# A change to a kernel

A Trainium2 kernel in Tile. Each change is traced through the code before it is run; then its result is given, and at the end why.

## The inputs

From the reference program:

~~~python
D_MODEL = 2048
BATCH = 1
SEQ = 512
DEPTH = 1
CHUNK = 64
Q_BLOCK = 128
D_MIX = D_MODEL
HGRN_WIDTH = D_MIX // 2
HGRN_DK = 128
HGRN_HEADS = HGRN_WIDTH // HGRN_DK
HGRN_DV = HGRN_WIDTH // HGRN_HEADS
FOX_WIDTH = D_MIX - HGRN_WIDTH
FOX_HEAD_DIM = 128
FOX_HEADS = FOX_WIDTH // FOX_HEAD_DIM
D_FF = ((8 * D_MODEL // 3 + 255) // 256) * 256
CONV_WIDTH = 3
EPS = 1e-6
FOX_GATE_BIAS_OFFSET = 2.0
IN_SIZES = (HGRN_HEADS * HGRN_DK, HGRN_HEADS * HGRN_DK, HGRN_WIDTH, HGRN_WIDTH,
            FOX_WIDTH, FOX_WIDTH, FOX_WIDTH, FOX_HEADS)
D_IN = sum(IN_SIZES)
kernel_name = "hymba_hgrn2_fox_convffn_block"
_drawn_inputs = setup_inputs
def setup_inputs(seed: int = 0) -> dict:
    key = jax.random.key(seed)
    ks = jax.random.split(key, 16)
    nrm = lambda k, shape, s: jax.random.normal(k, shape, jnp.float32) * s
    return {
        'x': nrm(ks[0], (BATCH, SEQ, D_MODEL), 1.0),
        'norm1_gain': 1.0 + nrm(ks[1], (DEPTH, D_MODEL), 0.02),
        'w_in': nrm(ks[2], (DEPTH, D_MODEL, D_IN), D_MODEL ** -0.5),
        'hgrn_lb_param': nrm(ks[3], (DEPTH + 1, HGRN_HEADS * HGRN_DK), 0.5),
        'hgrn_norm_gain': 1.0 + nrm(ks[4], (DEPTH, HGRN_DV), 0.02),
        'fox_gate_bias': FOX_GATE_BIAS_OFFSET + nrm(ks[5], (DEPTH, FOX_HEADS), 0.1),
        'w_out': nrm(ks[6], (DEPTH, D_MIX, D_MODEL), D_MIX ** -0.5),
        'norm2_gain': 1.0 + nrm(ks[7], (DEPTH, D_MODEL), 0.02),
        'w_ffn_gate': nrm(ks[8], (DEPTH, D_MODEL, D_FF), D_MODEL ** -0.5),
        'w_ffn_up': nrm(ks[9], (DEPTH, D_MODEL, D_FF), D_MODEL ** -0.5),
        'ffn_conv_w': nrm(ks[10], (DEPTH, CONV_WIDTH, D_FF), CONV_WIDTH ** -0.5),
        'ffn_conv_b': nrm(ks[11], (DEPTH, D_FF), 0.02),
        'w_ffn_down': nrm(ks[12], (DEPTH, D_FF, D_MODEL), D_FF ** -0.5),
        'final_norm_gain': 1.0 + nrm(ks[13], (D_MODEL,), 0.02),
    }
def setup_inputs(seed=0):
    import zlib
    import numpy as np
    out = dict(_drawn_inputs(seed))
    spreads = {}
    factors = {'norm1_gain': 2.73,
     'hgrn_norm_gain': 6.597,
     'fox_gate_bias': 3.868,
     'norm2_gain': 4.107,
     'ffn_conv_b': 6.111,
     'final_norm_gain': 2.776}
    for name, (base, spread) in spreads.items():
        noise = np.random.default_rng([zlib.crc32(name.encode()), seed]).standard_normal(out[name].shape)
        drawn = base * np.exp(spread * noise) if base else spread * noise
        out[name] = __import__('jax').numpy.asarray(drawn.astype(out[name].dtype))
    for name, factor in factors.items():
        out[name] = (out[name] * factor).astype(out[name].dtype)
    return out
~~~

## The kernel

This version passes the check below. Parts that the changes do not touch are left out, as marked.

~~~python
from contextlib import ExitStack
import concourse.bass as bass
import concourse.tile as tile
from concourse import mybir
from concourse._compat import with_exitstack
from concourse.masks import make_identity
F32 = mybir.dt.float32
F32R = mybir.dt.float32r
I32 = mybir.dt.int32
AF = mybir.ActivationFunctionType
ALU = mybir.AluOpType
AX = mybir.AxisListType
P = 128
T = 512
D = 2048
KT = D // P
NH = 8
FF = 5632
NF = FF // P
GF = 11
NG = NF // GF
EPS = 1e-6
SCALE = 128.0**-0.5
NEG = -1.0e30
RAW = 1024
PIECE = 512
NLATE = 4
ND = KT - NLATE
WOPEN = 4
FBW = 40
AHEAD = 2
WARM = 10
NPIECE_A = 72 * KT * P // PIECE
NPIECE_D = NF * KT * P // PIECE
QH = T // 2
KP = KT // 2
FORM = KP * P
LEAD = 2
DMA_SUMS = True
EVEN = 376
EVEN_CM = 24
EVEN_SM = 40
C_G1, C_G2, C_G3 = 0, 16, 32
C_LB = 48
C_HG = 64
C_CW = 65
C_CB = C_CW + 3 * NF
C_FB = C_CB + NF
N_C = C_FB + 1
@with_exitstack
def tile_hymba_block(ctx: ExitStack, tc: tile.TileContext, xT, wst, wgu, wdn, wfb, consts, out, out_t):
    nc = tc.nc
    v, s, pe, gp = nc.vector, nc.scalar, nc.tensor, nc.gpsimd
    pools = {}
    def opened(name, bufs, side="left", **kw):
        cm = tc.tile_pool(name=name, bufs=bufs, side=side, reuse_waits="tile", **kw)
        pools[name] = (cm, cm.__enter__())
        return pools[name][1]
    def closed(*names):
        for name in names:
            pools.pop(name)[0].__exit__(None, None, None)
    cp = opened("cp", 1)
    sm = opened("sm", 2)
    ev = opened("ev", 1)
    ev.tile([P, EVEN_SM], F32, name="even_sm")
    mm = opened("mm", 4, space=bass.MemoryType.PSUM)
    mx = opened("mx", 4, space=bass.MemoryType.PSUM)
    pa = opened("pa", 32)
    wr = opened("wr", 2)
    wp = opened("wp", 4)
    even = opened("even", 1, "right")
    even.tile([P, EVEN], F32, name="even")
    cm = opened("cm", 1, "right")
    cm.tile([P, EVEN_CM], F32, name="even_cm")
    po = opened("po", 34, "right")
    px = opened("px", 16, "right")
    def A(dt=F32):
        return pa.tile([P, T], dt, name="at", tag="a")
    def O(dt=F32, shape=(P, T)):
        return po.tile(list(shape), dt, name="ot", tag="o")
    def X():
        return px.tile([P, T], F32, name="xt", tag="x")
    def MM():
        return mm.tile([P, T], F32, name="mmt", tag="mm")
    def MX():
        return mx.tile([P, T], F32, name="mxt", tag="mx")
    def f32(ap):
        return ap.bitcast(F32)
    con = cp.tile([P, N_C], F32, name="con")
    s.dma_start(out=con, in_=consts)
    ones = cp.tile([P, P], F32, name="ones")
    gp.memset(ones, 1.0)
    lead = sm.tile([P, 1], F32, name="lead")
    s.activation(lead, ones[:, 0:1], AF.Copy)
    warm = MX()
    for _ in range(WARM):
        pe.matmul(warm[:, 0:P], lhsT=ones, rhs=ones, start=True, stop=True)
    ident = cp.tile([P, P], F32, name="ident")
    make_identity(nc, ident)
    onesd = cm.tile([P, P], F32R, name="onesd")
    gp.memset(f32(onesd), 1.0 / P)
    epst = cp.tile([P, 1], F32, name="epst")
    gp.memset(epst, EPS)
    causal = cm.tile([P, P], F32, name="causal")
    gp.memset(causal, 1.0)
    gp.affine_select(out=causal, in_=causal, compare_op=ALU.is_ge, fill=0.0, base=0,
                     pattern=[[1, P]], channel_multiplier=-1)
    cmask = cm.tile([P, P], F32, name="cmask")
    gp.memset(cmask, 0.0)
    gp.affine_select(out=cmask, in_=cmask, compare_op=ALU.is_ge, fill=NEG, base=0,
                     pattern=[[-1, P]], channel_multiplier=1)
    class Stream:
        def __init__(self, src, npiece, wr, wp):
            self.src, self.npiece, self.wr, self.wp = src, npiece, wr, wp
            self.n = 0
            self.made = 0
            self.parts = {}
            self.pool = None
        def make(self):
            piece = self.made
            self.made += 1
            r, roff = divmod(piece * PIECE, RAW)
            if roff == 0:
                self.raw = self.wr.tile([P, RAW], F32, name="raw", tag="raw")
                width = PIECE if r == 0 else RAW
                for c in range(0, RAW, width):
                    nc.sync.dma_start(out=self.raw[:, c:c + width], in_=self.src[r, :, c:c + width])
            if self.pool is None:
                hi = self.wp.tile([P, PIECE], F32R, name="whi", tag="whi")
                lo = self.wp.tile([P, PIECE], F32R, name="wlo", tag="wlo")
            else:
                hi, lo = self.pool(F32R), self.pool(F32R)
            src = self.raw[:, roff:roff + PIECE]
            s.activation(hi, src, AF.Copy)
            v.tensor_tensor(lo, src, f32(hi), op=ALU.subtract)
            self.parts[piece] = (hi, lo)
        def piece(self, ahead):
            piece, off = divmod(self.n * P, PIECE)
            while self.made <= min(piece + ahead, self.npiece - 1):
                self.make()
            self.parts = {p: x for p, x in self.parts.items() if p >= piece}
            return *self.parts[piece], off
        def block(self, ahead=AHEAD):
            hi, lo, off = self.piece(ahead)
            self.n += 1
            return hi[:, off:off + P], lo[:, off:off + P]
        def four(self, ahead=AHEAD):
            hi, lo, _ = self.piece(ahead)
            self.n += 4
            return hi, lo
    ws = Stream(wst, NPIECE_A, wr, wp)
    side = []
    def run(e):
        while e[1] <= 0:
            n = next(e[0], None)
            if n is None:
                side.remove(e)
                break
            e[1] = n
    def start(gen):
        side.append([gen, 0])
        run(side[-1])
    def step():
        for e in list(side):
            e[1] -= 1
            run(e)
    def finish():
        while side:
            step()
    def mms(ps, blocks, hs, first=True, last=True, ts=slice(0, T)):
        n = len(blocks)
        for i, (k, a, b) in enumerate(blocks):
            xh, xl = hs[k]
            pe.matmul(ps, lhsT=a, rhs=xh[:, ts], start=(first and i == 0), stop=False)
            pe.matmul(ps, lhsT=a, rhs=xl[:, ts], start=False, stop=False)
            pe.matmul(ps, lhsT=b, rhs=xh[:, ts], start=False, stop=(last and i == n - 1))
    def unit(ps, ks, hs, first=True, last=True):
        for i, k in enumerate(ks):
            mms(ps, [(k, *ws.block())], hs, first and i == 0, last and i == len(ks) - 1)
            step()
    def split(src, new, scale=None):
        hi, lo = new(F32R), new(F32R)
        if scale is None:
            s.activation(hi, src, AF.Copy)
            v.tensor_tensor(lo, src, f32(hi), op=ALU.subtract)
        else:
            s.activation(hi, src, AF.Copy, scale=scale)
            v.scalar_tensor_tensor(lo, src, scale, f32(hi), op0=ALU.mult, op1=ALU.subtract)
        return hi, lo
    def square_acc(acc, src, first, eng=v):
        if first:
            s.activation(acc, src, AF.Square)
        else:
            sq = sm.tile([P, T], F32, name="sq", tag="sq")
            sq = sq[:, 0:src.shape[1]]
            s.activation(sq, src, AF.Square)
            eng.tensor_tensor(acc, acc, sq, op=ALU.add)
    def rms_stats(accs, put, gap=0):
        n = accs[0].shape[1]
        m = n // P
        if gap:
            yield gap
        st = MX()
        for i in range(m):
            for j, acc in enumerate(accs):
                pe.matmul(st[:, i:i + 1], lhsT=acc[:, i * P:(i + 1) * P], rhs=ones[:, 0:1],
                          start=(j == 0), stop=(j == len(accs) - 1))
        va = sm.tile([P, 4], F32, name="va")[:, 0:m]
        v.tensor_scalar(va, st[:, 0:m], 1.0 / D, EPS, op0=ALU.mult, op1=ALU.add)
        sd = sm.tile([P, 4], F32, name="sd")[:, 0:m]
        s.activation(sd, va, AF.Sqrt)
        r0 = sm.tile([P, 4], F32, name="r0")[:, 0:m]
        v.reciprocal(r0, sd)
        u = sm.tile([P, 4], F32, name="u")[:, 0:m]
        for i in range(m):
            r = r0[:, i:i + 1]
            v.tensor_scalar(u[:, i:i + 1], r, r, va[:, i:i + 1], op0=ALU.mult, op1=ALU.mult)
        v.tensor_scalar(u, u, -0.5, 1.5, op0=ALU.mult, op1=ALU.add)
        dg = sm.tile([P, T], F32, name="dg", tag="sq")[:, 0:n]
        for i in range(m):
            v.tensor_scalar(dg[:, i * P:(i + 1) * P], ident, u[:, i:i + 1], r0[:, i:i + 1],
                            op0=ALU.mult, op1=ALU.mult)
        if gap:
            yield gap
        bc = MX()
        pe.matmul(bc[:, 0:n], lhsT=ones, rhs=dg, start=True, stop=True)
        put(u, r0, bc[:, 0:n])
    hs = []
    acc1 = O()
    def load_x(k):
        xk = X()
        nc.sync.dma_start(out=xk, in_=xT[k * P:(k + 1) * P, :])
        hs.append(split(xk, A, con[:, C_G1 + k:C_G1 + k + 1]))
        return xk
    def v_unit(first=False):
        pss = [MM() for _ in range(4)]
        for k in range(KT):
            if first:
                before(k)
            hi, lo = ws.four(0 if first and k < 8 else AHEAD)
            xh, xl = hs[k]
            for i in range(4):
                ts = slice(i * P, (i + 1) * P)
                pe.matmul(pss[i], lhsT=xh[:, ts], rhs=hi, start=(k == 0), stop=False)
                pe.matmul(pss[i], lhsT=xl[:, ts], rhs=hi, start=False, stop=False)
                pe.matmul(pss[i], lhsT=xh[:, ts], rhs=lo, start=False, stop=(k == KT - 1))
                step()
            if first:
                after(k)
        return pss
    def v_out(pss):
        vt = []
        for i in range(4):
            t = X()
            if i % 2 == 0:
                s.activation(t, pss[i], AF.Copy, scale=rt1[:, i:i + 1])
            else:
                v.tensor_scalar_mul(t, pss[i], rt1[:, i:i + 1])
            vt.append(t)
        return vt
    def v_out_split(pss):
        vt = []
        for i in range(3):
            hi = px.tile([P, T], F32R, name="xt", tag="x")
            s.activation(hi, pss[i], AF.Copy, scale=rt1[:, i:i + 1])
            lo = px.tile([P, T], F32R, name="xt", tag="x")
            v.scalar_tensor_tensor(lo, pss[i], rt1[:, i:i + 1], f32(hi), op0=ALU.mult, op1=ALU.subtract)
            vt.append((hi, lo))
        t = X()
        v.tensor_scalar_mul(t, pss[3], rt1[:, 3:4])
        vt.append(t)
        return vt
    rt1 = cp.tile([P, 4], F32, name="rt1")
    R = cp.tile([P, T], F32, name="R", tag="R")
    def put1(u, r0, bc):
        v.tensor_tensor(rt1, u, r0, op=ALU.mult)
        s.activation(R, bc, AF.Copy)
    def before(k):
        for j in range(max(2 * k - 1, 0), min(2 * k + 1, KT)):
            xs.append(load_x(j))
        if k == 12:
            start(rms_stats([acc1], put1, 7))
    def after(k):
        for j in range(max(2 * k - 8, 0), min(2 * k - 6, KT)):
            square_acc(acc1, xs[j], j == 0, gp)
    xs = []
    vts = v_out(v_unit(True))
    lbp = con[:, C_LB:C_LB + 16].rearrange("p (r h) -> p r h", r=2)
    lmx = cp.tile([P, NH], F32, name="lmx")
    v.tensor_tensor(lmx, lbp[:, 0, :], lbp[:, 1, :], op=ALU.max)
    le = cp.tile([P, 2, NH], F32, name="le")
    for r in range(2):
        v.tensor_tensor(le[:, r, :], lbp[:, r, :], lmx, op=ALU.subtract)
    s.activation(le, le, AF.Exp)
    v.tensor_tensor(lmx, le[:, 0, :], le[:, 1, :], op=ALU.add)
    v.reciprocal(lmx, lmx)
    lb = cp.tile([P, NH], F32, name="lb")
    v.tensor_tensor(lb, le[:, 0, :], lmx, op=ALU.mult)
    lc = cp.tile([P, NH], F32, name="lc")
    v.tensor_tensor(lc, le[:, 1, :], lmx, op=ALU.mult)
    nlc = cp.tile([P, NH], F32, name="nlc")
    v.tensor_scalar_mul(nlc, lc, -1.0)
    fst = O()
    gp.memset(fst, 0.0)
    scl = {}
    for nm in ("qm", "qi", "km", "ke"):
        scl[nm] = [cm.tile([P, 4, 2], F32, name=f"s{nm}{b}") for b in range(2)]
        for b in range(2):
            gp.memset(scl[nm][b], 1.0)
    oo = {}
    def until(st, name):
        while name not in st:
            yield 1
    def project(st, name):
        ps = MM()
        unit(ps, range(KT), hs)
        st[name] = ps
    def hgrn_mix(h, vt, st):
        hd = h % 4
        vs = slice(hd * P, (hd + 1) * P)
        yield from until(st, "z")
        z = O()
        v.tensor_tensor(z, st["z"], R, op=ALU.mult)
# ... lines 324 to 336 left out
        ev = e.rearrange("p (c b t) -> p c b t", b=2, t=64)
# ... lines 338 to 344 left out
        v.tensor_tensor(z, z, ei, op=ALU.mult)
        def scaled(src, sc):
            t = O()
            v.tensor_tensor(t.rearrange("p (c b t) -> p c b t", b=2, t=64),
                            src.rearrange("p (c b t) -> p c b t", b=2, t=64),
                            sc.unsqueeze(3).broadcast_to([P, 4, 2, 64]), op=ALU.mult)
            return t
# ... lines 352 to 359 left out
        at = O()
# ... lines 361 to 377 left out
        for n, ts in ((P, slice(64, P)), (64, slice(0, 64))):
# ... lines 379 to 383 left out
        S = O()
# ... lines 385 to 397 left out
        parts = split(osq, O)
# ... lines 399 to 411 left out
    def hgrn_gate(st):
        yield from until(st, "g")
        g = O()
        v.tensor_tensor(g, st["g"], R, op=ALU.mult)
        sg = O()
        s.activation(sg, g, AF.Sigmoid)
        v.tensor_tensor(g, g, sg, op=ALU.mult)
        st["gate"] = g
    def hgrn(h, vt):
        st = {}
        start(hgrn_gate(st))
        start(hgrn_mix(h, vt, st))
        for name in "zqg":
            project(st, name)
    sel = cm.tile([FBW, NH], F32R, name="sel")
    cq = cm.tile([P, 4, NH], F32, name="cq")
    wfs, c2 = [], []
    def gate_weights():
        gp.memset(f32(sel), 0.0)
        s.activation(sel[0:NH], ident[0:NH, 0:NH], AF.Copy)
        s.activation(sel[32:FBW], ident[32:FBW, 32:FBW], AF.Copy)
        for i in range(2):
            raw = sm.tile([P, 8, NH], F32, name="wf")
            gp.dma_start(out=raw, in_=wfb[:, 8 * i:8 * i + 8])
            wf = O(F32R, (P, 8, FBW))
            gp.memset(f32(wf), 0.0)
            s.activation(wf[:, :, 0:NH], raw, AF.Copy)
            v.tensor_tensor(wf[:, :, 32:FBW], raw, f32(wf[:, :, 0:NH]), op=ALU.subtract)
            wfs.append(wf)
    def O8():
        return O(F32, (NH, T))
# ... lines 443 to 464 left out
        s2 = O8()
        v.tensor_tensor(s2, ex, ex, op=ALU.mult)
# ... lines 467 to 491 left out
    def gates():
        pf = MM()
        for k in range(KT):
            for i in range(2):
                pe.matmul(pf[0:FBW], lhsT=wfs[k // 8][:, k % 8], rhs=hs[k][i],
                          start=(k == 0 and i == 0), stop=(k == KT - 1 and i == 1))
        start(gates_mix(pf))
# ... lines 499 to 506 left out
    def fox_mix(h, vt, st):
# ... lines 508 to 523 left out
        last = sm.tile([P, P], F32, name="last")
        def scores(i):
# ... lines 526 to 535 left out
            nm = sm.tile([P, 1], F32, name="nm")
            v.reduce_max(nm, t[:, 0:n], axis=AX.X, negate=True)
            rs = sm.tile([P, 1], F32, name="rs")
# ... lines 539 to 556 left out
        ts = []
# ... lines 558 to 562 left out
        yield 7
        turn(3, ts[3])
        yield 5
        pout = MX()
        for j in range(3):
            hi, lo = vt[j]
            mms(pout[:, j * P:T], [(0, hi[:, vs], lo[:, vs])], [pts[j]], first=(j == 0), last=False,
                ts=slice(j * P, T))
        pe.matmul(pout[:, 3 * P:T], lhsT=vt[3][:, vs], rhs=last, start=False, stop=True)
        o = O()
        s.activation(o, pout, AF.Copy)
        oo[NH + h] = o
    def fox(h, vt):
        st = {}
        start(fox_mix(h, vt, st))
        for name in "kq":
            project(st, name)
    for half in range(2):
        vts = v_out_split(v_unit())
        for h in range(4 * half, 4 * half + 4):
            fox(h, vts)
    dr = opened("dr", 1, space=bass.MemoryType.DRAM)
    x1d = dr.tile([KT, P, T], F32, name="x1d")
    actd = dr.tile([NF, 2, P, T], F32, name="actd")
    os_ = {}
    pss = [MM() for _ in range(WOPEN)]
    for ps in pss:
        for k in range(KT - 1):
            if k not in os_:
                os_[k] = split(oo[k], A)
            unit(ps, [k], os_, first=(k == 0), last=False)
    finish()
    os_[KT - 1] = split(oo[KT - 1], A)
    closed("px", "po", "cm")
    tt = opened("tt", 1, "right")
    xr = opened("xr", 1, "right")
    NAMES = ("b11", "n2", "b21", "t3", "n1", "n4", "b22")
    forms = {n: [] for n in NAMES}
    acc2 = tt.tile([P, T], F32, name="acc2")
    def form_tiles(pool, name, j):
        return [pool.tile([P, QH], F32R, name=f"{name}{c}{j}") for c in "hl"]
    early = {(n, j): form_tiles(tt, n, j) for n in NAMES for j in range(KP - 1)}
    def form(name, j, src):
        hi, lo = early[name, j] if j < KP - 1 else form_tiles(tl, name, j)
        s.activation(hi, src, AF.Copy)
        v.tensor_tensor(lo, src, f32(hi), op=ALU.subtract)
        forms[name].append((hi, lo))
    def pair_forms(j, ha, hb):
        b11, b12, b21, b22 = ha[:, 0:QH], ha[:, QH:T], hb[:, 0:QH], hb[:, QH:T]
        def temp():
            return xr.tile([P, QH], F32, name="tq", tag="tq", bufs=2)
        form("b11", j, b11)
        n1, n2 = temp(), temp()
        v.tensor_tensor(n1, b11, b12, op=ALU.subtract)
        v.scalar_tensor_tensor(n2, n1, -1.0, b22, op0=ALU.mult, op1=ALU.subtract)
        form("n1", j, n1)
        form("n2", j, n2)
        form("b21", j, b21)
        v.tensor_tensor(n2, n2, b21, op=ALU.add)
        form("n4", j, n2)
        t3 = temp()
        v.tensor_tensor(t3, b22, b12, op=ALU.subtract)
        form("t3", j, t3)
        form("b22", j, b22)
    hg = []
    def x1_out(d, ps):
        t = xr.tile([P, T], F32, name="xr", tag="xr")
        gp.dma_start(out=t, in_=xT[d * P:(d + 1) * P, :])
        v.tensor_tensor(t, t, ps, op=ALU.add)
        nc.sync.dma_start(out=x1d[d], in_=t)
        square_acc(acc2, t, d == 0)
        g = xr.tile([P, T], F32, name="hg", tag="hg", bufs=2)
        s.activation(g, t, AF.Copy, scale=con[:, C_G2 + d:C_G2 + d + 1])
        hg.append(g)
        if d % 2 and d < KT - 1:
            pair_forms(d // 2, hg[d - 1], hg[d])
    for d, ps in enumerate(pss):
        unit(ps, [KT - 1], os_, first=False)
        x1_out(d, ps)
    for d in range(WOPEN, KT):
        ps = MM()
        unit(ps, range(KT), os_)
        x1_out(d, ps)
    closed("wp", "wr", "pa")
    wf = opened("wf", 8)
    tl = opened("tl", 1)
    pair_forms(KP - 1, hg[-2], hg[-1])
    closed("xr")
    R2 = cp.tile([P, T], F32, name="R2", tag="R")
    nR2 = tl.tile([P, T], F32, name="nR2")
    def put2(u, r0, bc):
        s.activation(R2, bc, AF.Copy)
        s.activation(nR2, bc, AF.Copy, scale=-1.0)
    start(rms_stats([acc2], put2, 5))
    wh = opened("wh", LEAD + 2)
    gt = opened("gt", 1)
    ORDER = ("a11", "s2", "a12", "s3", "s1", "a22", "s4")
    raw = {}
    def W():
        return wf.tile([P, FORM], F32, name="wq", tag="wq")
    def load(f, name, q, q2=None):
        t = raw[f, name] = W()
        nc.sync.dma_start(out=t, in_=wgu[f, q])
        if q2 is not None:
            gp.dma_start(out=t, in_=wgu[f, q2], accum_op=ALU.add)
    def loads(f):
        if DMA_SUMS:
            load(f, "s1", 0, 1)
            load(f, "a11", 2)
            load(f, "s3", 0, 2)
            load(f, "a12", 3)
            load(f, "a22", 1)
        else:
            load(f, "a21", 0)
            load(f, "a22", 1)
            load(f, "a11", 2)
            load(f, "a12", 3)
    def add(f, name, x, y, into=None):
        t = raw[f, name] = W() if into is None else into
        v.tensor_tensor(t, raw[f, x], raw[f, y], op=ALU.add)
    def sums(f):
        if not DMA_SUMS:
            add(f, "s1", "a21", "a22")
            add(f, "s3", "a21", "a11", raw[f, "a21"])
        add(f, "s2", "s1", "a11")
    ready = {}
    def prepare(g):
        f, i = divmod(g, 7)
        if f >= NF:
            return
        if i == 0:
            sums(f)
            if f + 1 < NF:
                loads(f + 1)
        name = ORDER[i]
        if name == "s2":
            add(f, "s4", "s2", "a12")
        t = raw.pop((f, name))
        hi = wh.tile([P, FORM], F32R, name="fhi", tag="fhi")
        lo = wh.tile([P, FORM], F32R, name="flo", tag="flo")
        s.activation(hi, t, AF.Copy)
        v.tensor_tensor(lo, t, f32(hi), op=ALU.subtract)
        ready[g] = (hi, lo)
    def product(g, ps, first=True):
        prepare(g + LEAD)
        hi, lo = ready.pop(g)
        rhs = forms[NAMES[g % 7]]
        for j in range(KP):
            a, b = hi[:, j * P:(j + 1) * P], lo[:, j * P:(j + 1) * P]
            th, tl = rhs[j]
            kw = {"skip_group_check": not first}
            pe.matmul(ps, lhsT=a, rhs=th, start=(first and j == 0), stop=False, **kw)
            pe.matmul(ps, lhsT=a, rhs=tl, start=False, stop=False, **kw)
            pe.matmul(ps, lhsT=b, rhs=th, start=False, stop=(j == KP - 1), **kw)
            step()
    def half(pool):
        return pool.tile([P, QH], F32, name="pq", tag="mm" if pool is mm else "mx")
    def G(name, shape=(P, T), dt=F32):
        return gt.tile(list(shape), dt, name=name, tag=name)
    def glu(f):
        cw = con[:, C_CW + 3 * f:C_CW + 3 * f + 3]
        g = 7 * f
        L, H = slice(0, QH), slice(QH, T)
        x, y, z, w = half(mm), half(mx), half(mm), half(mx)
        p1, u2, u3 = (G(n, (P, QH)) for n in ("p1", "u2", "u3"))
        a, uu = G("a"), G("uu")
        product(g, x)
        s.activation(p1, x, AF.Copy)
        product(g + 1, y)
        v.tensor_tensor(u2, p1, y, op=ALU.add)
        product(g + 2, x, first=False)
        s.activation(a[:, L], x, AF.Copy)
        product(g + 3, y, first=False)
        v.tensor_tensor(u3, p1, y, op=ALU.add)
        product(g + 4, z)
        v.tensor_tensor(uu[:, H], u3, z, op=ALU.add)
        product(g + 5, w)
        v.tensor_tensor(uu[:, L], u3, w, op=ALU.subtract)
        product(g + 6, z, first=False)
        v.tensor_tensor(a[:, H], u2, z, op=ALU.add)
        v.tensor_tensor(a, a, R2, op=ALU.mult)
        t = G("t")
        s.activation(t, a, AF.Identity, scale=cw[:, 2:3], bias=con[:, C_CB + f:C_CB + f + 1])
        v.scalar_tensor_tensor(t[:, 1:T], a[:, 0:T - 1], cw[:, 1:2], t[:, 1:T], op0=ALU.mult, op1=ALU.add)
        v.scalar_tensor_tensor(t[:, 2:T], a[:, 0:T - 2], cw[:, 0:1], t[:, 2:T], op0=ALU.mult, op1=ALU.add)
        v.tensor_tensor(uu, uu, nR2, op=ALU.mult)
        s.activation(t, t, AF.Silu)
        v.tensor_tensor(uu, uu, t, op=ALU.mult)
        hi, lo = G("ah", dt=F32R), G("al", dt=F32R)
        s.activation(hi, uu, AF.Copy)
        v.tensor_tensor(lo, uu, f32(hi), op=ALU.subtract)
        for i, part in enumerate((hi, lo)):
            nc.sync.dma_start(out=actd[f, i], in_=f32(part))
    loads(0)
    for g in range(LEAD):
        prepare(g)
    for f in range(NF):
        glu(f)
    closed("gt", "wh", "tl", "wf", "tt")
    wr = opened("wr", 3)
    wp = opened("wp", 4)
    pq = opened("pq", 50, "right")
    py = opened("py", 22, "right")
    ws = Stream(wdn, NPIECE_D, wr, wp)
    def Q(dt=F32):
        return pq.tile([P, T], dt, name="qt", tag="q")
    def O():
        return py.tile([P, T], F32, name="ot", tag="o")
    def A():
        return py.tile([P, T], F32, name="yt", tag="y", bufs=9)
    X = O
    def acts_of(f):
        parts = (Q(F32R), Q(F32R))
        for i, part in enumerate(parts):
            gp.dma_start(out=f32(part), in_=actd[f, i])
        return parts
    acts = [acts_of(f) for f in range(GF)]
    x1 = []
    for d in range(KT):
        t = X()
        gp.dma_start(out=t, in_=x1d[d])
        x1.append(t)
    for g in range(NG - 1):
        nxt = []
        for d in range(KT):
            ps = MX()
            unit(ps, range(GF), acts)
            v.tensor_tensor(x1[d], x1[d], ps, op=ALU.add)
            if d < GF:
                nxt.append(acts_of((g + 1) * GF + d))
        acts = nxt
    x1t, g3 = [], O()
    def turn_late():
        dg = sm.tile([P, T], F32, name="dg", tag="sq")
        for j in range(NLATE):
            v.tensor_scalar_mul(dg[:, j * P:(j + 1) * P], ident, con[:, C_G3 + ND + j:C_G3 + ND + j + 1])
        for i in range(4):
# ... lines 800 to 802 left out
            t = O()
            s.activation(t, pt, AF.Copy)
            x1t.append(t)
            yield 3
        pg = MX()
        pe.matmul(pg, lhsT=ones, rhs=dg, start=True, stop=True)
        s.activation(g3, pg, AF.Copy)
    start(turn_late())
    acc3 = O()
    for d in range(ND):
        ps = MX()
# ... lines 814 to 819 left out
    part = sm.tile([P, 4], F32, name="part")
    def sums3():
        yield 5
        st = MX()
        for i in range(4):
            pe.matmul(st[:, i:i + 1], lhsT=acc3[:, i * P:(i + 1) * P], rhs=ones[:, 0:1], start=True, stop=True)
        v.tensor_scalar(part, st[:, 0:4], 1.0 / D, EPS, op0=ALU.mult, op1=ALU.add)
    def gained(i):
        ys = {}
        for d in range(0, ND, 4):
            ys[d] = A().rearrange("p (j t) -> p j t", j=4)
            for j in range(4):
                s.activation(ys[d][:, j], x1[d + j][:, i * P:(i + 1) * P], AF.Copy,
                             scale=con[:, C_G3 + d + j:C_G3 + d + j + 1])
        return ys
    def norm(i, ps, ys, gap):
        ts = slice(i * P, (i + 1) * P)
        z = x1t[i]
        v.tensor_tensor(z, z, ps, op=ALU.add)
        sq = A()
        va, sd, r, u = (sm.tile([P, 1], F32, name=n, tag=n) for n in ("va", "sd", "r0", "u"))
        s.activation(sq, z, AF.Square, accum_out=va)
        v.tensor_scalar(va, va, 1.0 / D, part[:, i:i + 1], op0=ALU.mult, op1=ALU.add)
        s.activation(sd, va, AF.Sqrt)
        v.reciprocal(r, sd)
        v.tensor_scalar(u, r, r, va, op0=ALU.mult, op1=ALU.mult)
        v.tensor_scalar(u, u, -0.5, 1.5, op0=ALU.mult, op1=ALU.add)
        dg = sm.tile([P, P], F32, name="dg", tag="sq")
        v.tensor_scalar(dg, ident, u, r, op0=ALU.mult, op1=ALU.mult)
        v.tensor_tensor(u, u, r, op=ALU.mult)
        v.scalar_tensor_tensor(z, z, u, g3, op0=ALU.mult, op1=ALU.mult)
        nc.sync.dma_start(out=out_t[ts, :], in_=z)
        if gap:
            yield gap
        bc = MX()[:, 0:P]
        pe.matmul(bc, lhsT=ones, rhs=dg, start=True, stop=True)
        for d, y in ys.items():
            v.tensor_tensor(y, y, bc.unsqueeze(1).broadcast_to([P, 4, P]), op=ALU.mult)
            nc.sync.dma_start(out=out[d * P:(d + 4) * P, ts].rearrange("(j p) t -> p j t", p=P), in_=y)
    start(sums3())
    for i in range(4):
        ys = gained(i)
        ps = MX()
        for k, (hi, lo) in enumerate(late):
            xh, xl = (x[:, i * P:(i + 1) * P] for x in acts[k])
            pe.matmul(ps, lhsT=xh, rhs=hi, start=(k == 0), stop=False)
            pe.matmul(ps, lhsT=xl, rhs=hi, start=False, stop=False)
            pe.matmul(ps, lhsT=xh, rhs=lo, start=False, stop=(k == GF - 1))
            step()
        start(norm(i, ps, ys, 6 if i < 3 else 0))
    finish()
    closed("py", "pq", "wp", "wr", "even", "dr", "mx", "mm", "ev", "sm", "cp")
def _weights(w_in, w_out, w_gate, w_up, w_down):
    import numpy as np
    def cols(w, c0, n):
        return w[:, c0:c0 + n].reshape(-1, P, n).transpose(1, 0, 2).reshape(P, -1)
    W = 1024
    parts = []
    for half in range(2):
        parts.append(cols(w_in, 2 * W + half * 512, 512))
        for h in range(4 * half, 4 * half + 4):
            parts += [cols(w_in, c * W + h * P, P) for c in (1, 0, 3)]
    for half in range(2):
        parts.append(cols(w_in, 6 * W + half * 512, 512))
        for h in range(4 * half, 4 * half + 4):
            parts += [cols(w_in, c * W + h * P, P) for c in (5, 4)]
    last = D - P
    parts += [cols(w_out[:last], d * P, P) for d in range(WOPEN)]
    parts += [cols(w_out[last:], d * P, P) for d in range(WOPEN)]
    parts += [cols(w_out, d * P, P) for d in range(WOPEN, KT)]
    head, parts = parts, []
    for g in range(NG):
        rows = w_down[g * GF * P:(g + 1) * GF * P]
        nd = KT if g + 1 < NG else ND
        parts += [cols(rows, d * P, P) for d in range(nd)]
        parts += [cols(rows, nd * P, D - nd * P)] if nd < KT else []
    def rows_of(parts):
        n = sum(p.shape[1] for p in parts) // RAW
        flat = np.concatenate(parts, axis=1)
        return np.ascontiguousarray(flat.reshape(P, n, RAW).transpose(1, 0, 2))
    wgu = np.stack([w.reshape(KP, 2, P, NF, P).transpose(3, 1, 2, 0, 4) for w in (w_up, w_gate)], axis=1)
    return rows_of(head), np.ascontiguousarray(wgu.reshape(NF, 4, P, FORM)), rows_of(parts)
def kernel(**inputs):
    import numpy as np
    import concourse.bacc as bacc
    from concourse.bass_utils import run_bass_kernel_spmd
    a = {k: np.asarray(x) for k, x in inputs.items()}
    w_in = a["w_in"][0]
    wst, wgu, wdn = _weights(w_in, a["w_out"][0], a["w_ffn_gate"][0], a["w_ffn_up"][0], a["w_ffn_down"][0])
    arrays = {
        "xT": np.ascontiguousarray(a["x"][0].T),
        "wst": wst, "wgu": wgu, "wdn": wdn,
        "wfb": np.ascontiguousarray(w_in[:, 7168:7176].reshape(KT, P, NH).transpose(1, 0, 2)),
    }
    con = np.zeros((P, N_C), np.float32)
    con[:, C_G1:C_G1 + 16] = a["norm1_gain"][0].reshape(KT, P).T
    con[:, C_G2:C_G2 + 16] = a["norm2_gain"][0].reshape(KT, P).T
    con[:, C_G3:C_G3 + 16] = a["final_norm_gain"].reshape(KT, P).T
    con[:, C_LB:C_LB + 16] = a["hgrn_lb_param"].reshape(2, NH, P).transpose(2, 0, 1).reshape(P, 16)
    con[:, C_HG] = a["hgrn_norm_gain"][0]
    con[:, C_CW:C_CW + 3 * NF] = a["ffn_conv_w"][0].reshape(3, NF, P).transpose(2, 1, 0).reshape(P, 3 * NF)
    con[:, C_CB:C_CB + NF] = a["ffn_conv_b"][0].reshape(NF, P).T
    con[0:NH, C_FB] = a["fox_gate_bias"][0]
    arrays["consts"] = con
    nc = bacc.Bacc("TRN2", target_bir_lowering=False, num_devices=1)
    aps = [nc.dram_tensor(n, arrays[n].shape, F32, kind="ExternalInput").ap() for n in ("xT", "wst", "wgu", "wdn", "wfb", "consts")]
    y = nc.dram_tensor("yT", (ND * P, T), F32, kind="ExternalOutput").ap()
    yt = nc.dram_tensor("y", (T, NLATE * P), F32, kind="ExternalOutput").ap()
# ... lines 928 to 932 left out
~~~

## The check

Each version is built for the chip and then run in the instruction-level simulator with its race detector on. The run must end, and the outputs must be finite and agree with the reference within bounds. A version can fail by a data race, a semaphore race, a deadlock, NaN or inf, wrong values, a read of memory that it has not written, or a refusal by the build. The simulator fills memory that was never written with NaN and refuses most reads of bytes that still belong to an earlier tile. Tile gives a tile its slot at its first write; tiles of one tag take their slots in the order in which the code first writes them, while other ready work may be reordered; a deadlock over slots is found when the kernel is built.

## Change 1, to the kernel above

~~~diff
--- before.py
+++ after.py
@@ -1,4 +1,4 @@
-from contextlib import ExitStack
+from contextlib import ExitStack, nullcontext
 import concourse.bass as bass
 import concourse.tile as tile
 from concourse import mybir
@@ -23,6 +23,7 @@
 SCALE = 128.0**-0.5
 NEG = -1.0e30
 RAW = 1024
+LASTK = (4, 5, 3, 6, 0, 1, 7, 2, 8, 9, 10, 11, 12, 13, 14, 15)
 PIECE = 512
 NLATE = 4
 ND = KT - NLATE
@@ -36,7 +37,7 @@
 KP = KT // 2
 FORM = KP * P
 LEAD = 2
-DMA_SUMS = True
+SHIFT = 16
 EVEN = 376
 EVEN_CM = 24
 EVEN_SM = 40
@@ -59,6 +60,8 @@
     def closed(*names):
         for name in names:
             pools.pop(name)[0].__exit__(None, None, None)
+    def shifted(n):
+        opened("sh", 1).tile([P, n], F32, name="shift")
     cp = opened("cp", 1)
     sm = opened("sm", 2)
     ev = opened("ev", 1)
@@ -131,8 +134,8 @@
             else:
                 hi, lo = self.pool(F32R), self.pool(F32R)
             src = self.raw[:, roff:roff + PIECE]
-            s.activation(hi, src, AF.Copy)
-            v.tensor_tensor(lo, src, f32(hi), op=ALU.subtract)
+            queue_ends[:] = [s.activation(hi, src, AF.Copy),
+                             v.tensor_tensor(lo, src, f32(hi), op=ALU.subtract)]
             self.parts[piece] = (hi, lo)
         def piece(self, ahead):
             piece, off = divmod(self.n * P, PIECE)
@@ -148,6 +151,7 @@
             hi, lo, _ = self.piece(ahead)
             self.n += 4
             return hi, lo
+    queue_ends = []
     ws = Stream(wst, NPIECE_A, wr, wp)
     side = []
     def run(e):
@@ -167,13 +171,14 @@
     def finish():
         while side:
             step()
+    last_mm = []
     def mms(ps, blocks, hs, first=True, last=True, ts=slice(0, T)):
         n = len(blocks)
         for i, (k, a, b) in enumerate(blocks):
             xh, xl = hs[k]
             pe.matmul(ps, lhsT=a, rhs=xh[:, ts], start=(first and i == 0), stop=False)
             pe.matmul(ps, lhsT=a, rhs=xl[:, ts], start=False, stop=False)
-            pe.matmul(ps, lhsT=b, rhs=xh[:, ts], start=False, stop=(last and i == n - 1))
+            last_mm[:] = [pe.matmul(ps, lhsT=b, rhs=xh[:, ts], start=False, stop=(last and i == n - 1))]
     def unit(ps, ks, hs, first=True, last=True):
         for i, k in enumerate(ks):
             mms(ps, [(k, *ws.block())], hs, first and i == 0, last and i == len(ks) - 1)
@@ -195,16 +200,16 @@
             sq = sq[:, 0:src.shape[1]]
             s.activation(sq, src, AF.Square)
             eng.tensor_tensor(acc, acc, sq, op=ALU.add)
-    def rms_stats(accs, put, gap=0):
+    def rms_stats(accs, put, gap, behind=False):
         n = accs[0].shape[1]
         m = n // P
-        if gap:
-            yield gap
+        yield gap
         st = MX()
-        for i in range(m):
-            for j, acc in enumerate(accs):
-                pe.matmul(st[:, i:i + 1], lhsT=acc[:, i * P:(i + 1) * P], rhs=ones[:, 0:1],
-                          start=(j == 0), stop=(j == len(accs) - 1))
+        with tc.issue_after(last_mm[0].ins) if behind else nullcontext():
+            for i in range(m):
+                for j, acc in enumerate(accs):
+                    pe.matmul(st[:, i:i + 1], lhsT=acc[:, i * P:(i + 1) * P], rhs=ones[:, 0:1],
+                              start=(j == 0), stop=(j == len(accs) - 1))
         va = sm.tile([P, 4], F32, name="va")[:, 0:m]
         v.tensor_scalar(va, st[:, 0:m], 1.0 / D, EPS, op0=ALU.mult, op1=ALU.add)
         sd = sm.tile([P, 4], F32, name="sd")[:, 0:m]
@@ -220,8 +225,7 @@
         for i in range(m):
             v.tensor_scalar(dg[:, i * P:(i + 1) * P], ident, u[:, i:i + 1], r0[:, i:i + 1],
                             op0=ALU.mult, op1=ALU.mult)
-        if gap:
-            yield gap
+        yield gap
         bc = MX()
         pe.matmul(bc[:, 0:n], lhsT=ones, rhs=dg, start=True, stop=True)
         put(u, r0, bc[:, 0:n])
@@ -281,8 +285,11 @@
         if k == 12:
             start(rms_stats([acc1], put1, 7))
     def after(k):
-        for j in range(max(2 * k - 8, 0), min(2 * k - 6, KT)):
-            square_acc(acc1, xs[j], j == 0, gp)
+        js = range(16 * (k - 5) // 7, 16 * (k - 4) // 7) if 5 <= k < 12 else []
+        if js:
+            with tc.issue_after(queue_ends[0].ins), tc.issue_after(queue_ends[1].ins):
+                for j in js:
+                    square_acc(acc1, xs[j], j == 0)
     xs = []
     vts = v_out(v_unit(True))
     lbp = con[:, C_LB:C_LB + 16].rearrange("p (r h) -> p r h", r=2)
@@ -596,34 +603,38 @@
     closed("px", "po", "cm")
     tt = opened("tt", 1, "right")
     xr = opened("xr", 1, "right")
-    NAMES = ("b11", "n2", "b21", "t3", "n1", "n4", "b22")
+    NAMES = ("b11", "n1", "b21", "n2", "b22", "n4", "t3")
     forms = {n: [] for n in NAMES}
     acc2 = tt.tile([P, T], F32, name="acc2")
     def form_tiles(pool, name, j):
         return [pool.tile([P, QH], F32R, name=f"{name}{c}{j}") for c in "hl"]
-    early = {(n, j): form_tiles(tt, n, j) for n in NAMES for j in range(KP - 1)}
+    early = {(n, j): form_tiles(tt, n, j) for n in NAMES[::-1] for j in range(KP - 1)[::-1]}
     def form(name, j, src):
         hi, lo = early[name, j] if j < KP - 1 else form_tiles(tl, name, j)
         s.activation(hi, src, AF.Copy)
         v.tensor_tensor(lo, src, f32(hi), op=ALU.subtract)
         forms[name].append((hi, lo))
-    def pair_forms(j, ha, hb):
-        b11, b12, b21, b22 = ha[:, 0:QH], ha[:, QH:T], hb[:, 0:QH], hb[:, QH:T]
-        def temp():
-            return xr.tile([P, QH], F32, name="tq", tag="tq", bufs=2)
+    def temp():
+        return xr.tile([P, QH], F32, name="tq", tag="tq", bufs=2)
+    def first_forms(j, ha):
+        b11, b12 = ha[:, 0:QH], ha[:, QH:T]
         form("b11", j, b11)
-        n1, n2 = temp(), temp()
+        n1 = temp()
         v.tensor_tensor(n1, b11, b12, op=ALU.subtract)
+        form("n1", j, n1)
+        return n1
+    def other_forms(j, ha, hb, n1):
+        b12, b21, b22 = ha[:, QH:T], hb[:, 0:QH], hb[:, QH:T]
+        form("b21", j, b21)
+        n2 = temp()
         v.scalar_tensor_tensor(n2, n1, -1.0, b22, op0=ALU.mult, op1=ALU.subtract)
-        form("n1", j, n1)
         form("n2", j, n2)
-        form("b21", j, b21)
+        form("b22", j, b22)
         v.tensor_tensor(n2, n2, b21, op=ALU.add)
         form("n4", j, n2)
         t3 = temp()
         v.tensor_tensor(t3, b22, b12, op=ALU.subtract)
         form("t3", j, t3)
-        form("b22", j, b22)
     hg = []
     def x1_out(d, ps):
         t = xr.tile([P, T], F32, name="xr", tag="xr")
@@ -634,70 +645,74 @@
         g = xr.tile([P, T], F32, name="hg", tag="hg", bufs=2)
         s.activation(g, t, AF.Copy, scale=con[:, C_G2 + d:C_G2 + d + 1])
         hg.append(g)
-        if d % 2 and d < KT - 1:
-            pair_forms(d // 2, hg[d - 1], hg[d])
+        if d == KT - 2:
+            return
+        if d == KT - 1:
+            other_forms(KP - 1, hg[-2], hg[-1], n1_last)
+        elif d % 2:
+            other_forms(d // 2, hg[d - 1], hg[d], first_forms(d // 2, hg[d - 1]))
     for d, ps in enumerate(pss):
         unit(ps, [KT - 1], os_, first=False)
         x1_out(d, ps)
     for d in range(WOPEN, KT):
         ps = MM()
-        unit(ps, range(KT), os_)
-        x1_out(d, ps)
+        unit(ps, range(KT) if d < KT - 1 else LASTK, os_)
+        if d < KT - 1:
+            x1_out(d, ps)
     closed("wp", "wr", "pa")
-    wf = opened("wf", 8)
     tl = opened("tl", 1)
-    pair_forms(KP - 1, hg[-2], hg[-1])
-    closed("xr")
+    n1_last = first_forms(KP - 1, hg[-1])
     R2 = cp.tile([P, T], F32, name="R2", tag="R")
     nR2 = tl.tile([P, T], F32, name="nR2")
     def put2(u, r0, bc):
         s.activation(R2, bc, AF.Copy)
         s.activation(nR2, bc, AF.Copy, scale=-1.0)
-    start(rms_stats([acc2], put2, 5))
+    wf = opened("wf", 8)
+    shifted(SHIFT)
     wh = opened("wh", LEAD + 2)
-    gt = opened("gt", 1)
-    ORDER = ("a11", "s2", "a12", "s3", "s1", "a22", "s4")
+    ORDER = ("a11", "s1", "a12", "s2", "s4", "a22", "s3")
     raw = {}
     def W():
         return wf.tile([P, FORM], F32, name="wq", tag="wq")
     def load(f, name, q, q2=None):
-        t = raw[f, name] = W()
+        if (f, name) not in raw:
+            raw[f, name] = W()
+        t = raw[f, name]
         nc.sync.dma_start(out=t, in_=wgu[f, q])
         if q2 is not None:
             gp.dma_start(out=t, in_=wgu[f, q2], accum_op=ALU.add)
     def loads(f):
-        if DMA_SUMS:
+        if f == 0:
+            raw[f, "s3"] = W()
+            load(f, "a11", 2)
+            load(f, "s1", 0)
+            load(f, "a22", 1)
+            load(f, "a12", 3)
+            load(f, "s3", 0, 2)
+        else:
+            load(f, "a11", 2)
             load(f, "s1", 0, 1)
-            load(f, "a11", 2)
-            load(f, "s3", 0, 2)
             load(f, "a12", 3)
             load(f, "a22", 1)
-        else:
-            load(f, "a21", 0)
-            load(f, "a22", 1)
-            load(f, "a11", 2)
-            load(f, "a12", 3)
-    def add(f, name, x, y, into=None):
-        t = raw[f, name] = W() if into is None else into
+            load(f, "s3", 0, 2)
+    def add(f, name, x, y):
+        t = raw[f, name] = W()
         v.tensor_tensor(t, raw[f, x], raw[f, y], op=ALU.add)
-    def sums(f):
-        if not DMA_SUMS:
-            add(f, "s1", "a21", "a22")
-            add(f, "s3", "a21", "a11", raw[f, "a21"])
-        add(f, "s2", "s1", "a11")
     ready = {}
     def prepare(g):
         f, i = divmod(g, 7)
-        if f >= NF:
+        if f >= NF or g in ready:
             return
-        if i == 0:
-            sums(f)
-            if f + 1 < NF:
-                loads(f + 1)
+        if i == 0 and f + 1 < NF:
+            loads(f + 1)
         name = ORDER[i]
+        if (f, name) == (0, "s1"):
+            v.tensor_tensor(raw[f, name], raw[f, name], raw[f, "a22"], op=ALU.add)
+        if name == "s1":
+            add(f, "s2", "s1", "a11")
         if name == "s2":
             add(f, "s4", "s2", "a12")
-        t = raw.pop((f, name))
+        t = raw[f, name]
         hi = wh.tile([P, FORM], F32R, name="fhi", tag="fhi")
         lo = wh.tile([P, FORM], F32R, name="flo", tag="flo")
         s.activation(hi, t, AF.Copy)
@@ -713,7 +728,7 @@
             kw = {"skip_group_check": not first}
             pe.matmul(ps, lhsT=a, rhs=th, start=(first and j == 0), stop=False, **kw)
             pe.matmul(ps, lhsT=a, rhs=tl, start=False, stop=False, **kw)
-            pe.matmul(ps, lhsT=b, rhs=th, start=False, stop=(j == KP - 1), **kw)
+            last_mm[:] = [pe.matmul(ps, lhsT=b, rhs=th, start=False, stop=(j == KP - 1), **kw)]
             step()
     def half(pool):
         return pool.tile([P, QH], F32, name="pq", tag="mm" if pool is mm else "mx")
@@ -724,22 +739,23 @@
         g = 7 * f
         L, H = slice(0, QH), slice(QH, T)
         x, y, z, w = half(mm), half(mx), half(mm), half(mx)
-        p1, u2, u3 = (G(n, (P, QH)) for n in ("p1", "u2", "u3"))
+        p1, p5, u2, u3 = (G(n, (P, QH)) for n in ("p1", "p5", "u2", "u3"))
         a, uu = G("a"), G("uu")
         product(g, x)
         s.activation(p1, x, AF.Copy)
-        product(g + 1, y)
-        v.tensor_tensor(u2, p1, y, op=ALU.add)
+        product(g + 1, z)
+        s.activation(p5, z, AF.Copy)
         product(g + 2, x, first=False)
         s.activation(a[:, L], x, AF.Copy)
-        product(g + 3, y, first=False)
+        product(g + 3, y)
+        v.tensor_tensor(u2, p1, y, op=ALU.add)
+        product(g + 4, z, first=False)
+        v.tensor_tensor(a[:, H], u2, z, op=ALU.add)
+        product(g + 5, w)
+        product(g + 6, y, first=False)
         v.tensor_tensor(u3, p1, y, op=ALU.add)
-        product(g + 4, z)
-        v.tensor_tensor(uu[:, H], u3, z, op=ALU.add)
-        product(g + 5, w)
+        v.tensor_tensor(uu[:, H], u3, p5, op=ALU.add)
         v.tensor_tensor(uu[:, L], u3, w, op=ALU.subtract)
-        product(g + 6, z, first=False)
-        v.tensor_tensor(a[:, H], u2, z, op=ALU.add)
         v.tensor_tensor(a, a, R2, op=ALU.mult)
         t = G("t")
         s.activation(t, a, AF.Identity, scale=cw[:, 2:3], bias=con[:, C_CB + f:C_CB + f + 1])
@@ -756,9 +772,14 @@
     loads(0)
     for g in range(LEAD):
         prepare(g)
+    x1_out(KT - 1, ps)
+    closed("xr")
+    gt = opened("gt", 1)
+    start(rms_stats([acc2], put2, 4 * KP, behind=True))
     for f in range(NF):
         glu(f)
-    closed("gt", "wh", "tl", "wf", "tt")
+    closed("gt", "wh", "sh", "wf", "tl", "tt")
+    yp = opened("yp", 8)
     wr = opened("wr", 3)
     wp = opened("wp", 4)
     pq = opened("pq", 50, "right")
@@ -769,7 +790,7 @@
     def O():
         return py.tile([P, T], F32, name="ot", tag="o")
     def A():
-        return py.tile([P, T], F32, name="yt", tag="y", bufs=9)
+        return yp.tile([P, T], F32, name="yt", tag="y")
     X = O
     def acts_of(f):
         parts = (Q(F32R), Q(F32R))
@@ -868,7 +889,7 @@
             step()
         start(norm(i, ps, ys, 6 if i < 3 else 0))
     finish()
-    closed("py", "pq", "wp", "wr", "even", "dr", "mx", "mm", "ev", "sm", "cp")
+    closed("py", "pq", "wp", "wr", "yp", "even", "dr", "mx", "mm", "ev", "sm", "cp")
 def _weights(w_in, w_out, w_gate, w_up, w_down):
     import numpy as np
     def cols(w, c0, n):
@@ -886,7 +907,9 @@
     last = D - P
     parts += [cols(w_out[:last], d * P, P) for d in range(WOPEN)]
     parts += [cols(w_out[last:], d * P, P) for d in range(WOPEN)]
-    parts += [cols(w_out, d * P, P) for d in range(WOPEN, KT)]
+    parts += [cols(w_out, d * P, P) for d in range(WOPEN, KT - 1)]
+    order = np.concatenate([np.arange(k * P, (k + 1) * P) for k in LASTK])
+    parts.append(cols(w_out[order], last, P))
     head, parts = parts, []
     for g in range(NG):
         rows = w_down[g * GF * P:(g + 1) * GF * P]
~~~

### Trace

1. The diff, in order.
   - `nullcontext` import, `LASTK`, `SHIFT`; `DMA_SUMS` removed; `shifted` opens pool `sh`.
   - `queue_ends` and `last_mm` keep instruction handles; no memory is touched.
   - `rms_stats` always yields `gap` twice; its stats matmuls may sit in `issue_after`.
   - `after(k)` squares `xs` on VectorE at k 5..11.
   - `NAMES` is reordered; `pair_forms` becomes `first_forms` and `other_forms`; tag `tq`.
   - The d=15 unit uses `LASTK`; its `x1_out` moves after `prepare(0)` and `prepare(1)`.
   - `tl`, `wf`, `sh`, `wh` open before `xr` closes; `gt` opens after.
   - `ORDER`, `loads`, `add`, `prepare` are rewritten over tag `wq`, 8 slots.
   - `glu` gets a new order and `p5`; the stats gap becomes `4 * KP`.
   - `A()` moves to pool `yp`, 8 slots; the host reorders rows of the last `w_out` block.

2. `after(k)`. At k=5 the range is 0..1, at k=8 it is 6..8, and at k=11 it is 13..15. All 16 tiles are covered once, with j=0 first. `before(5)` has loaded j up to 10, and `before(8)` all 16, so each `xs[j]` exists. `queue_ends` was filled by the stream pieces. acc1 is complete in code at k=11, and the generator starts at k=12. This closes.

3. `LASTK`. `unit` takes blocks in list order, and the host concatenates row blocks by the same `LASTK`. The list holds 0..15 once each. Columns `last:` are d=15. Values agree.

4. Forms for pair 7. `first_forms(KP - 1, hg[-1])` runs when `hg` ends at d=14, so it uses ha=hg14. After `x1_out(15)`, `hg[-2]` is 14 and `hg[-1]` is 15. `n1_last` occupies one of two `tq` slots, n2 the other, and t3 reuses n1's slot after n1's readers. hg15 takes hg13's slot. `ps` is still the d=15 tile, since no `MM()` intervenes. This closes.

5. The algebra. With n1=b11-b12, n2=b12-b11-b22, n4=n2+b21 and t3=b22-b12, the pairs become a11/b11, s1/n1, a12/b21, s2/n2, s4/b22, a22/n4, s3/t3. The old pairs were the same: s1/n1, s2/n2, s3/t3, s4/b22, a22/n4. In `glu`, p5 is s1·n1 and z accumulates s1·n1+s4·b22; y is s2·n2, then +s3·t3. uu[H]=p1+y+p5 matches the old u3+z. The values agree.

6. gt is 4·1024+5·2048=14336, for 210848 against about 208 KiB. With xr (8192) in place of gt the total is 204704. The printed tiles fit; a small tile in left-out lines could add to sm or cp.

7. Down phase. yp holds 8 tiles where y held 9, so the sum falls by 2048. Per i there are three `gained` tiles and one `sq`: 3, 4, 7, 8. By `gained(2)` the six steps of `norm(0)` have passed, so its readers precede in code. Pool closing order on each side is a stack. This closes.

8. When is R2 written? `start(rms_stats([acc2], put2, 4 * KP, behind=True))` has gap 32. `product` calls `step()` once per j, 8 per product. The stats come after step 32 (product 3 ends), and `bc` with `put2` after step 64, which is the end of product g=7, in glu(1). But glu(0) has only 56 steps, then emits `v.tensor_tensor(a, a, R2, op=ALU.mult)` and later `v.tensor_tensor(uu, uu, nR2, op=ALU.mult)`. Neither tile has a writer earlier in code. This is a real fault: a read of unwritten tiles.

9. Slots of `wq`: is there a cycle? First writes in code order follow.
   - `loads(0)`: a11, s1, a22, a12, s3. The s3 tile is created first but written last. Five slots are taken.
   - `prepare(0)`: `if i == 0 and f + 1 < NF: loads(f + 1)` writes a11', s1', a12' (eight slots), then a22' and s3'.
   - `prepare(1)`: `add(f, "s2", "s1", "a11")` first-writes s2, the eleventh tile.
   So a22' and s3' need two releases before s2 can have a slot.

10. Which of the eight can be released before s2 is written?
   - a11 and s1 are both read by the s2 add itself.
   - a12 is read by the s4 add in `prepare(3)`, which needs s2.
   - a22 is last read by the split in `prepare(5)`. The `fhi` tag has LEAD+2=4 slots, taken in order; the fourth first write is `prepare(3)`, the split of s2. The sixth must come after it, so it needs s2.
   - s3 is split in `prepare(6)`, later still.
   - a11', s1' and a12' are read only by `prepare(7)` and after.
   None can be released, so a22' waits for a release that needs s2, and s2 stands behind a22' and s3' in the tag's order.

11. Does the old order hold a hidden way out of this count? It wrote s2 in `sums(f)` before `loads(f + 1)`: six tiles, then s1' and a11' filled eight. The remaining three took the slots of a11 (free after its split), s3 (split fourth) and s1 (split fifth), and s4 took a22's. None of these releases needed s4. So the old order drains with 8 slots, and the cycle of step 10 is new. Reordering ready work does not help, since order inside one tag is fixed.

12. Weighing. Two faults are certain on the printed code. The slot cycle is met at the second load of f=1, before any glu(0) tail can be scheduled; the R2 read stands behind products that need the blocked s2. The build is therefore expected to find the slot deadlock first. The alternative is that the unwritten R2 read is reported.

Verdict before the run: it deadlocks (chance of passing: 3 in 100).

### Result

The version deadlocked.

~~~text
DeadlockException: Deadlock detected!
Tile wq_7574 (needed by I-7575, InstDMACopy from kernel.py::681) is waiting for a slot of tag 'wq' (without tag= or offset=, a tile's tag is its name) of pool 'wf' (bufs=8); all of that tag's slots are held by wq_7556, wq_7557, wq_7559, wq_7561, wq_7563, wq_7567, wq_7569, wq_7572.
If the tiles on a line above must be live at the same time, raise bufs= for their tag or give some of them another tag.
  line 951, in kernel: with tile.TileContext(nc) as tc:
~~~

## Trying a fix

Steps 9 and 10: `wq_7574`, a22', is refused at line 681 while the eight named tiles fill `wf`, `bufs=8`. A repair must first-write s2 and s4 before `loads(f + 1)`. Step 8's early R2 and nR2 read is mended too, by a shorter gap.

~~~diff
--- before.py
+++ after.py
@@ -704,6 +704,4 @@
         if f >= NF or g in ready:
             return
-        if i == 0 and f + 1 < NF:
-            loads(f + 1)
         name = ORDER[i]
         if (f, name) == (0, "s1"):
@@ -713,4 +711,6 @@
         if name == "s2":
             add(f, "s4", "s2", "a12")
+            if f + 1 < NF:
+                loads(f + 1)
         t = raw[f, name]
         hi = wh.tile([P, FORM], F32R, name="fhi", tag="fhi")
@@ -776,5 +776,5 @@
     closed("xr")
     gt = opened("gt", 1)
-    start(rms_stats([acc2], put2, 4 * KP, behind=True))
+    start(rms_stats([acc2], put2, 3 * KP, behind=True))
     for f in range(NF):
         glu(f)
~~~

Seven tiles precede a11', the eighth. Then s1', a12', a22' and s3' take the slots of a11, s1, a12 and s2, released by `prepare(3)`. Next s2', s4' and a11'' take those of s4, a22 and s3. With gap 24, `put2` runs after step 48, before the 56 steps of glu(0) end; tag `mx` has four slots. No space is added. The remaining risk is a fault hidden in left-out lines or in the issue edges. Chance of passing: 88 in 100.

The patched version passed the check.

The run confirms that the slot cycle is gone and that no unwritten `R2` or `nR2` is read; the patched version was not run on a chip. No run tested either hunk alone. The try's "must" is too strong. By the same count, a11' and s1' could still be written before s2, provided that s4 comes before the other three loads; no run tested that split. To put s2 alone ahead of all five loads would not do: the new `ORDER` splits s4 before a22 and s3, so s3' would wait for a release that needs s4. The patch cures both faults. It gives up prefetch: each `loads(f + 1)` moves from `prepare(7 * f)` to three prepares later, and the stats come after 24 steps, not 32. Shortening only the second gap would keep the first at 32.

## Why change 1 failed

Tiles of one tag are first written in code order, by the check's description, and a slot returns only after its tile's last reader. So none of the releases that a blocked tile needs may wait for a tile behind it. Before the change `sums(f)` wrote s2 ahead of `loads(f + 1)`.

The second rule is that a tile's writer must precede its reader in code. Two gaps of 5 used to place `put2` after 10 steps of glu(0), well ahead of the reads.

On a chip. The build stops while the instructions are being ordered, so no program exists and nothing reaches a chip.

The trace in hindsight. Steps 9 and 10 decided it, and the message agrees. Step 12 is false where it says "at the second load of f=1": the blocked tile is the fourth of f=1, a22, as step 9 had it. Step 1 is false where it says that `after(k)` squares `xs` on VectorE: `square_acc` squares with `s.activation` on ScalarE, and only the adds move from GpSimd to VectorE. This does not touch the verdict.

Step 8's second fault recounts correctly, but no run shows its outcome, because the build stopped first. The patched version does not have it: two gaps of 24 place `put2` after step 48. Step 6 leaves room for unseen small tiles; the patched version allocates the same tiles and passed, so they fit.

To carry over. When a change moves the first write of a derived tile behind a prefetch of the same tag, count the tag's tiles in write order. Check that each needed release has a last reader that does not itself wait for a later tile of that tag. When a writer runs from a step counter, count the steps before its first reader.
